# A change to a kernel

A Trainium2 kernel in raw Bass. Each change is traced through the code before it is run; then its result is given, and at the end why.

## The inputs

From the reference program:

~~~python
D_MODEL = 2048
BATCH = 1
SEQ = 256
DEPTH = 1
EPS = 1e-6
SSD_WIDTH = D_MODEL // 2
SSD_HEAD_DIM = 64
SSD_HEADS = SSD_WIDTH // SSD_HEAD_DIM
SSD_GROUPS = 2
SSD_STATE = 128
SSD_CONV = 4
SSD_CHUNK = 128
ATT_WIDTH = D_MODEL - SSD_WIDTH
ATT_HEAD_DIM = 128
ATT_HEADS = ATT_WIDTH // ATT_HEAD_DIM
ATT_KV_HEADS = 4
IDX_HEADS = 16
IDX_HEAD_DIM = 64
IDX_TOPK_MAX = 256
Q_BLOCK = 128
D_FF = 4 * D_MODEL
MIX_WIDTH = SSD_WIDTH + ATT_WIDTH
DT_COL_SCALE = 0.1
N_Z = SSD_WIDTH
N_BC = SSD_GROUPS * SSD_STATE
CONV_CH = SSD_WIDTH + 2 * N_BC
N_DT = SSD_HEADS
N_Q = ATT_HEADS * ATT_HEAD_DIM
N_KV = ATT_KV_HEADS * ATT_HEAD_DIM
N_QI = IDX_HEADS * IDX_HEAD_DIM
N_KI = IDX_HEAD_DIM
N_WI = IDX_HEADS
IN_SIZES = (N_Z, CONV_CH, N_DT, N_Q, N_KV, N_KV, N_QI, N_KI, N_WI)
IN_WIDTH = N_Z + CONV_CH + N_DT + N_Q + 2 * N_KV + N_QI + N_KI + N_WI
N_MIXERS = 4
FOX_HEADS = 16
FOX_HEAD_DIM = D_MODEL // FOX_HEADS
LRU_WIDTH = 2688
LRU_BLOCKS = 16
CONV_WIDTH = 4
LRU_C = 8.0
def setup_inputs(seed=0):
    out = dict(first_inputs(seed))
    for name, value in second_inputs(seed + 1).items():
        if name != "x":
            out[name + "_2"] = value
    return out
def setup_inputs(seed=0):
    import zlib
    import numpy as np
    out = dict(_drawn_inputs(seed))
    spreads = {}
    factors = {'conv_b': 6.945,
     'g_ssd': 12.521,
     'g_q': 8.0,
     'g_k': 8.0,
     'g_kidx': 4.6,
     'g_mlp': 3.274,
     'fox_b_f_2': 24.48,
     'norm_g_2': 8.0}
    for name, (base, spread) in spreads.items():
        noise = np.random.default_rng([zlib.crc32(name.encode()), seed]).standard_normal(out[name].shape)
        drawn = base * np.exp(spread * noise) if base else spread * noise
        out[name] = __import__('jax').numpy.asarray(drawn.astype(out[name].dtype))
    for name, factor in factors.items():
        out[name] = (out[name] * factor).astype(out[name].dtype)
    return out
~~~

## The kernel

This version passes the check below. Parts that the changes do not touch are left out, as marked.

~~~python
from contextlib import ExitStack
import concourse.bass as bass
from concourse import mybir
P = 128
TOK = 256
NT = TOK // P
D = 2048
KT = D // P
EPS = 1e-6
NEG = -1e30
SSD_W, HEADS_S, HD_S, GROUPS, STATE, TAPS = 1024, 16, 64, 2, 128, 4
HPG = HEADS_S // GROUPS
CONV_CH = SSD_W + 2 * GROUPS * STATE
HEADS_A, KV_A, HD = 8, 4, 128
HEADS_I, HD_I = 16, 64
# ... lines 16 to 21 left out
C_V = C_K + KV_A * HD
C_QI = C_V + KV_A * HD
# ... lines 24 to 27 left out
HEADS_F = 16
F = 4 * D
HALF = F // 2
UP = HALF // 512
DOWN = D // 512
HT = HALF // P
# ... lines 34 to 36 left out
ALU = mybir.AluOpType
# ... lines 38 to 43 stand in the diff
    ctx = ExitStack()
    with ctx:
        def sem(name):
            return ctx.enter_context(nc.semaphore(name))
        def sb(name, shape, dt=F32):
            return ctx.enter_context(nc.sbuf_tensor(name, shape, dt))
        X = sb("X", [P, NT, D])
# ... lines 51 to 60 stand in the diff
            end = start
            for layer in layers:
                at = start
                for name, shape, dt in layer:
                    T[name] = nc.alloc_sbuf_tensor_at(name, shape, dt, offset=at)
                    size = 2 if dt == BF16 else 4
                    for n in shape[1:]:
                        size *= n
                    at += -(-size // 32) * 32
                end = max(end, at)
            assert end <= nc.sbuf_usable_end
            return end
        T = {}
# ... lines 74 to 80 stand in the diff
                            ("BM", [P, NT, GROUPS * STATE], F32), ("Y", [P, NT, SSD_W], F32),
# ... lines 82 to 88 stand in the diff
                    [("ST", [P, GROUPS, 512], F32)])
        at = region(at, [("U", [P, CONV_CH // P, TAPS - 1 + TOK], F32)],
                    [("Q", [P, NT, HEADS_A * HD], F32), ("K", [P, NT, KV_A * HD], F32)],
                    [("Z", [P, NT, SSD_W], F32)])
        at = region(at, [("QI", [P, HEADS_I // 2, TOK], F32), ("R", [P, 2, 512], F32)],
                    [("QT", [P, HEADS_A, TOK], F32), ("KTt", [P, KV_A, TOK], F32)])
        at = region(at, [("KI2", [P, NT, 2 * HD_I], F32), ("KIT", [P, TOK], F32), ("SC", [P, 3 * P], F32),
                         ("WK", [P, TOK], F32), ("GT", [P, TOK], F32), ("EQ", [P, TOK], F32),
# ... lines 97 to 104 stand in the diff
        region(at, [("FV", [P, NT, D], F32), ("PTf", [P, HEADS_F, 3 * P], F32), ("Lf", [P, 2, 3 * P], F32),
                    ("FS", [P, 10, NT * HEADS_F], F32), ("FB", [P, HEADS_F], F32),
                    ("NCB", [P, NT, HEADS_F], BF16), ("NC", [P, NT, 3 * HEADS_F], F32),
                    ("NCT", [3 * HEADS_F, TOK], BF16), ("OH", [3 * HEADS_F, HEADS_F], BF16),
# ... lines 109 to 120 stand in the diff
        bank = [ctx.enter_context(nc.psum_tensor(f"bank{i}", [P, 512], F32)) for i in range(8)]
        acc = [[bank[0], bank[1]], [bank[2], bank[3]]]
        side = bank[4:8]
        raw_landed = [sem(f"raw_landed{i}") for i in range(4)]
        hi_ready = sem("hi_ready")
        lo_ready = sem("lo_ready")
        chunk_used = sem("chunk_used")
        acc_freed = [[sem(f"acc_freed{p}{b}") for b in range(2)] for p in range(2)]
        side_full = [sem(f"side_full{i}") for i in range(4)]
        side_free = [sem(f"side_free{i}") for i in range(4)]
        x_landed = [sem(f"x_landed{i}") for i in range(4)]
        g_landed = sem("g_landed")
        narrow_landed = sem("narrow_landed")
        narrow_high = sem("narrow_high")
        narrow_low = sem("narrow_low")
        g1_landed = sem("g1_landed")
        vec_landed = sem("vec_landed")
        gs_landed = sem("gs_landed")
        fb_landed = sem("fb_landed")
        consts_ready = sem("consts_ready")
        pool_order = sem("pool_order")
        dve_order = sem("dve_order")
        act_order = sem("act_order")
        sum_ready = sem("sum_ready")
# ... lines 145 to 151 stand in the diff
        hl_ready = sem("hl_ready")
        out_stored = sem("out_stored")
        x_final = sem("x_final")
        step = {n: sem(n) for n in (
            "ki_var", "ki_std", "ki_rows", "scores_used",
            "qk_var", "qk_std", "qk_normed", "logits_ready", "exp_ready", "probs_ready",
# ... lines 158 to 165 stand in the diff
               ("k", C_K), ("q", C_Q), ("q", C_Q + 512),
# ... lines 167 to 173 left out
        B_WOUT, O_WOUT = B_WIN + len(WIN), O_WIN + len(WIN)
        B_M1, O_M1 = B_WOUT + DOWN, O_WOUT + DOWN
        B_HALF, O_HALF = UP + 2 * DOWN, UP + DOWN
        B_FOX, O_FOX = B_M1 + 2 * B_HALF, O_M1 + 2 * O_HALF
        B_FOUT, O_FOUT = B_FOX + len(FOX), O_FOX + len(FOX)
        B_M2, O_M2 = B_FOUT + DOWN, O_FOUT + DOWN
# ... lines 180 to 182 left out
        def use(name):
            uses[name] = (len(uses) % 4, len(uses) // 4)
# ... lines 185 to 210 left out
        for h in range(HEADS_F):
            FOX_AT[FOX_S + 2 * h].append(("S", 1, h))
# ... lines 213 to 218 stand in the diff
            for u in MIX_AT[n]:
                use(u)
# ... lines 221 to 226 left out
        for n in range(8):
            use(("xt", 3, n))
        def score_heads(g):
# ... lines 230 to 236 stand in the diff
        def wait_full(eng, name):
            b, n = uses[name]
            eng.wait_ge(side_full[b], n + 1)
        def wait_emptied(eng, name):
            b, n = uses[name]
            eng.wait_ge(side_free[b], n + 1)
        def wait_free(eng, name):
            b, n = uses[name]
            if n:
                eng.wait_ge(side_free[b], n)
        def full(ins, name):
            ins.then_inc(side_full[uses[name][0]], 1)
        def free(ins, name):
            ins.then_inc(side_free[uses[name][0]], 1)
# ... lines 251 to 257 left out
        def _(sp):
            def chunk(w, b, j, k0, col):
                if not (isinstance(b, int) and b == 0):
                    sp.wait_ge(chunk_used, 4 * b + j - 3)
                src = w[k0 * P:(k0 + 4) * P, col].rearrange("(k p) n -> p k n", p=P)
                sp.dma_start(raw[:, j, :, :], src).then_inc(raw_landed[j], 16)
            def panel(w, b, k0, col):
                for j in range(4):
                    chunk(w, b, j, k0 + 4 * j, slice(col, col + 512))
# ... lines 267 to 281 stand in the diff
                                chunk(w_a, b + 2 * i + s, j, 4 * j,
                                      bass.ds(half * HALF + 512 * (2 * i + s), 512))
                    panel(w_a, b + UP - 1, 0, half * HALF + 512 * (UP - 1))
# ... lines 285 to 327 stand in the diff
                pool.memset(t[:, :], 0.0).then_inc(pool_order, 1)
            def causal_select(t):
                for c in (0, 2 * P):
                    last = pool.affine_select(out=t[:, c:c + P], in_=t[:, c:c + P], compare_op=ALU.is_ge,
                                              fill=NEG, base=0, pattern=[[-1, P]], channel_multiplier=1)
                return last
            pool.memset(ident[:, :], 0.0).then_inc(pool_order, 1)
            causal(FMm)
            pool.memset(U[:, :, 0:TAPS - 1], 0.0).then_inc(pool_order, 1)
# ... lines 337 to 346 left out
            pool.dma_start(PR[0:48, :], conv_w[0].rearrange("j (i p) -> (j i) p", p=P)).then_inc(vec_landed, 16)
# ... lines 348 to 353 stand in the diff
            pool.dma_start(GS[:, :], g_ssd[0].unsqueeze(0).broadcast_to([P, SSD_W])).then_inc(gs_landed, 16)
# ... lines 355 to 371 left out
        def _(act):
            order = [0]
            def after(ins):
                order[0] += 1
                ins.then_inc(act_order, 1)
                act.wait_ge(act_order, order[0])
            def hi(b, j):
                act.wait_ge(raw_landed[j], landed(b, j))
                act.activation(wh[:, j, :, :], raw[:, j, :, :], ACT.Copy).then_inc(hi_ready, 1)
# ... lines 381 to 383 left out
            def take_quarter(m, q):
# ... lines 385 to 393 stand in the diff
                hi(b, 0)
# ... lines 395 to 444 left out
            def mlp(b0, o0, u0, which):
                def relu(u, o_par, k, b):
                    if k == 0:
                        act.wait_ge(chunk_used, 4 * b + 4)
                    act.wait_ge(hl_ready, 2 * u + k + 1)
                    act.activation(RB[:, k, :], acc[o_par][k][:, :], ACT.Relu)\
                       .then_inc(acc_freed[o_par][k], 1)
                def high(u, k, tile):
                    act.wait_ge(sq_ready, 2 * u + k + 1)
                    act.activation(hh[:, tile, :], RB[:, k, :].rearrange("p (f t) -> p f t", f=2), ACT.Copy)\
                       .then_inc(hh_ready, 1)
                def hidden(j, u, o_par, b, tile0):
                    if j < 2:
                        relu(u, o_par, j, b)
                    if j in (1, 2):
                        k = j - 1
                        at = tile0 + 2 * k
                        high(u, k, slice(at, at + 2) if isinstance(at, int) else bass.ds(at, 2))
                for half in range(2):
                    b, o, u = b0 + half * B_HALF, o0 + half * O_HALF, u0 + half * UP
                    for j in range(2 if half else 3, 4):
                        hi(b, j)
                    with act.Fori(0, UP // 2 - 1) as i:
                        for s in (1, 2):
                            for j in range(4):
                                hi(b + 2 * i + s, j)
                                hidden(j, u + 2 * i + s - 1, (o + s - 1) % 2, b + 2 * i + s - 1,
                                       4 * (2 * i + s - 1))
                    for j in range(4):
                        hi(b + UP - 1, j)
                        hidden(j, u + UP - 2, (o + UP - 2) % 2, b + UP - 2, 4 * (UP - 2))
                    for n in range(DOWN):
                        for j in range(8):
                            hi(b + UP + 2 * n + j // 4, j % 4)
                            if n == 0 and j < 3:
                                hidden(j, u + UP - 1, (o + UP - 1) % 2, b + UP - 1, 4 * (UP - 1))
                            if which == 4 and half == 0 and n == 0 and 3 <= j < 7:
                                squares(3, j - 3)
                            if half == 1 and n > 0 and j == 3:
                                squares(which, n - 1)
                            if half == 1 and n > 0 and j == 5 and which == 1:
                                take_quarter(2, n - 1)
                    last = b + UP + 2 * DOWN
# ... lines 488 to 502 stand in the diff
                    if t < NT - 1 or q < 3:
# ... lines 504 to 506 left out
            def dt_logs(T, asked, told):
                act.wait_ge(asked, 1)
                act.activation(T[:, 2, :], T[:, 1, :], ACT.Exp).then_inc(told, 1)
                act.wait_ge(asked, 2)
                act.activation(T[:, 4, :], T[:, 3, :], ACT.Ln).then_inc(told, 1)
# ... lines 512 to 553 left out
            def mix_side(n):
# ... lines 555 to 563 left out
                if n == 10:
                    wait_full(act, ("rbc", 0))
# ... lines 566 to 572 stand in the diff
                    act.activation(DTS[:, 8, 0:16], VB[:, 16:32], ACT.Exp).then_inc(step["dt_b"], 1)
# ... lines 574 to 738 left out
        def _(dve):
            order = [0]
            def after(ins):
                order[0] += 1
# ... lines 743 to 749 stand in the diff
                dve.wait_ge(xh_ready, sem_n)
                bk = side_bank(name)[:, :]
                dst = slice(2 * n, 2 * n + 2)
                ins = dve.tensor_tensor(XL[:, dst, :].rearrange("p k t -> p (k t)"), bk,
                                        XH[:, dst, :].bitcast(F32).rearrange("p k t -> p (k t)"), ALU.subtract)
                free(ins, name)
# ... lines 756 to 762 left out
            def inverse_root(m, n):
# ... lines 764 to 777 stand in the diff
                    low_quarter(m, 2)
# ... lines 779 to 786 stand in the diff
# ... lines 787 to 789 left out
            def log1p_exp(T, ready, done, n0):
                dve.wait_ge(done, n0 + 1)
                dve.tensor_scalar(T[:, 3, :], T[:, 2, :], 1.0, None, ALU.add).then_inc(ready, 1)
# ... lines 793 to 802 left out
            def add_panel(o, b, q, dst, scale=None, first=False):
                dve.wait_ge(chunk_used, 4 * b + 4)
                cols = slice(512 * q, 512 * q + 512)
                for t in range(NT):
# ... lines 807 to 809 left out
                    elif scale is not None:
                        ins = dve.scalar_tensor_tensor(out=dst[:, t, cols], in0=src, scalar=scale[:, t:t + 1],
# ... lines 812 to 870 left out
            def mlp(b0, o0, u0, dst, m):
# ... lines 872 to 886 left out
                for half in range(2):
# ... lines 888 to 890 left out
                    with dve.Fori(0, UP // 2 - 1) as i:
                        for s in (1, 2):
                            for j in range(4):
                                lo(b + 2 * i + s, j)
                                hidden(j, u + 2 * i + s - 1, (o + s - 1) % 2, i + (o + s - 1) // 2 + 1,
# ... lines 896 to 903 stand in the diff
                            lo(b + UP + 2 * n + j // 4, j % 4)
# ... lines 905 to 907 left out
                            if n > 0 and j == 1:
                                add_panel(o + UP + n - 1, b + UP + 2 * n - 1, n - 1, dst, scale,
# ... lines 910 to 921 stand in the diff
# ... lines 922 to 927 left out
            def summed(o):
                for t in range(NT):
                    dve.wait_ge(acc_freed[o % 2][t], o // 2 + 1)
                dve.engine_nop().then_inc(sum_ready, 1)
# ... lines 932 to 936 left out
            def narrow_rows(m):
# ... lines 938 to 943 left out
                free(ins, ("narrow_rows", m))
# ... lines 945 to 951 stand in the diff
                dve.tensor_scalar(SQS[:, 0:2], SQS[:, 0:2], 1.0 / HD_I, EPS, ALU.mult, ALU.add)\
# ... lines 953 to 1183 left out
                dve.tensor_tensor(T[:, 7, :], T[:, 6, :], T[:, 5, :], ALU.subtract).then_inc(step["lf_ready"], 1)
# ... lines 1185 to 1194 left out
                dve.tensor_tensor(p2, p2, p1, ALU.subtract).then_inc(step["nc_ready"], 1)
# ... lines 1196 to 1204 left out
            def fox_side(n):
# ... lines 1206 to 1217 left out
                if n >= 18 and n % 2 == 0:
                    attn_probs(1, (n - 18) // 2, Lf, FST)
# ... lines 1220 to 1239 stand in the diff
                for j in range(4):
# ... lines 1241 to 1259 left out
            for n in range(DOWN):
                for j in range(4):
# ... lines 1262 to 1265 left out
                            attn_low(h)
# ... lines 1267 to 1275 stand in the diff
            for k in range(2):
                dve.memset(RB[:, k, :], 0.0).then_inc(hl_ready, 1)
# ... lines 1278 to 1291 left out
            def fox_panel(q):
                cols, o = slice(512 * q, 512 * q + 512), O_FOUT + q
# ... lines 1294 to 1317 stand in the diff
                                                   op0=ALU.mult, op1=ALU.add)
# ... lines 1319 to 1325 stand in the diff
                ins.then_inc(step["hb_gained"], 1)
# ... lines 1327 to 1331 left out
            for n in range(DOWN):
                for j in range(4):
                    if n or j >= 2:
                        lo(B_FOUT + n, j)
                    if n == 0 and j >= 2:
# ... lines 1337 to 1366 stand in the diff
            mlp(B_M2, O_M2, 2 * UP, HB, 3)
# ... lines 1368 to 1372 left out
            dve.wait_ge(step["hb_gained"], 4)
            for q in range(4):
                cols = slice(512 * q, 512 * q + 512)
                for t in range(NT):
                    ins = dve.scalar_tensor_tensor(out=X[:, t, cols], in0=HB[:, t, cols], scalar=rstd[:, 5, t:t + 1],
# ... lines 1378 to 1380 left out
        def _(pe):
            def acc_wait(o, n=None):
                n = o // 2 if n is None else n
                if not (isinstance(n, int) and n == 0):
# ... lines 1385 to 1391 stand in the diff
                        sh, sl = (z[:, k0 + kk, t * P:(t + 1) * P] for z in (h, l))
                        mh, ml = wh[:, j, kk, :], wl[:, j, kk, :]
                        pe.matmul(o, sh, mh, start=first and kk == 0, stop=False)
                        pe.matmul(o, sh, ml, start=False, stop=False)
# ... lines 1396 to 1403 stand in the diff
                        mh, ml = XH[:, k0 + kk, :], XL[:, k0 + kk, :]
                        pe.matmul(o, sh, mh, start=first and kk == 0 and f % 2 == 0, stop=False,
                                  skip_group_check=True)
                        pe.matmul(o, sh, ml, start=False, stop=False, skip_group_check=True)
# ... lines 1408 to 1421 stand in the diff
                if not late:
                    turn_quarter(m, 0)
                    turn_quarter(m, 1)
# ... lines 1425 to 1432 stand in the diff
                    if not late and j < 2:
# ... lines 1434 to 1443 left out
            def mlp(m, b0, o0, u0):
                for half in range(2):
                    b, o, u = b0 + half * B_HALF, o0 + half * O_HALF, u0 + half * UP
                    if half == 0:
                        first_panel(cols, m, b, o)
                    else:
                        panel(cols, b, o)
                    with pe.Fori(0, UP // 2 - 1) as i:
                        for s in (1, 2):
                            for k in range(2):
                                pe.wait_ge(acc_freed[(o + s) % 2][k], i + (o + s) // 2)
                            for j in range(4):
                                cols(b + 2 * i + s, j, (o + s) % 2, j == 0, j == 3, 4 * j)
                    panel(cols, b + UP - 1, o + UP - 1)
                    for n in range(DOWN):
                        on = o + UP + n
                        acc_wait(on)
                        for j in range(8):
                            if n == 0:
                                pe.wait_ge(hl_ready, 2 * (u + j) + 4)
                            rows(b + UP + 2 * n + j // 4, j % 4, on % 2, j == 0, j == 7, 4 * j, hh, hl)
                            if half == 1 and m == 1 and n > 0 and j == 3:
                                turn_quarter(2, n - 1)
# ... lines 1467 to 1503 left out
            def turn4(name, blocks):
                for i, blk in enumerate(blocks):
                    mm = pe.transpose(side_bank(name)[:, i * P:(i + 1) * P], blk, ident[:, :])
                return mm
            def fill(name):
# ... lines 1509 to 1515 stand in the diff
                    o = bk[0:h.shape[2], 0:TOK]
                    for k in range(KT):
                        pe.matmul(o, h[:, k, :], XH[:, k, :], start=k == 0, stop=False)
                        pe.matmul(o, h[:, k, :], XL[:, k, :], start=False, stop=False)
                        mm = pe.matmul(o, l[:, k, :], XH[:, k, :], start=False, stop=k == KT - 1)
                elif kind == "narrow_rows":
                    m = name[1]
                    src = FTT if m else SMT
                    wait_emptied(pe, ("narrow", m))
                    w = src.shape[0]
                    for t in range(NT):
                        mm = pe.transpose(bk[:, t * w:(t + 1) * w], src[:, t * P:(t + 1) * P], ident[0:w, 0:w])
                elif kind == "rbc":
                    pe.wait_ge(step["rs_ready"], 1 if name[1] == 0 else 2)
                    for t in range(NT):
# ... lines 1531 to 1538 stand in the diff
                elif kind == "score":
                    if name[1] == 0:
                        wait_emptied(pe, "ki")
                    mm = index_scores(name[1])
# ... lines 1543 to 1615 left out
                else:
                    pe.wait_ge(step["nc_ready"], 1)
                    for t in range(NT):
                        mm = pe.transpose(bk[0:3 * HEADS_F, t * P:(t + 1) * P], NC[:, t, :], ident[:, :])
                full(mm, name)
            def side_work(plan, n):
# ... lines 1622 to 1627 stand in the diff
                    panel(cols if kind in TFORM else rows, B_WIN + n, O_WIN + n, MIX_AT, 4 * n)
# ... lines 1629 to 1676 left out
~~~

## The check

Each version is built for the chip and then run in the instruction-level simulator with its race detector on. The run must end, and the outputs must be finite and agree with the reference within bounds. A version can fail by a data race, a semaphore race, a deadlock, NaN or inf, wrong values, a read of memory that it has not written, or a refusal by the build. The simulator fills memory that was never written with NaN and refuses most reads of bytes that still belong to an earlier tile. The race detector takes semaphore waits and drains, with what follows from them, as order. Queue order serves between TensorE's matmuls and transposes, except in the row-tile case below; on another engine it does not order a compute instruction's write after an earlier compute instruction's read, whatever the distance. It also counts as data races, when nothing orders them, two engines on one PSUM bank and 32-partition quadrant, reads included; two matmuls from different row tiles of one tiling mode into one bank and quadrant; and two Pool instructions in which different Q7 cores both read or both write the same 16 partitions, the cores being counted from each operand's start partition. A wait on an engine's compute instruction covers its earlier compute instructions. Most reads of SBUF or PSUM bytes last written under another tensor's name are refused, padding included.

## Change 1, to the kernel above

~~~diff
--- before.py
+++ after.py
@@ -38,6 +38,7 @@
 ACT = mybir.ActivationFunctionType
 AX = mybir.AxisListType.X
 SCALE = HD ** -0.5
+PARAMS = TAPS * 12 + 14
 def hybrid_then_fox(nc, x, g_mix, w_in, conv_w, conv_b, dt_bias, a_log, d_skip, g_ssd, g_q, g_k,
                     g_kidx, w_out, g_mlp, w_up, w_down, norm_g, mlp_w1, mlp_w2, fox_w_in, fox_b_f,
                     fox_w_out, out):
@@ -51,10 +52,11 @@
         XH = sb("XH", [P, KT, TOK], F32R)
         XL = sb("XL", [P, KT, TOK], F32R)
         wh = sb("wh", [P, 4, 4, 512], F32R)
-        G = sb("G", [P, D])
         ident = sb("ident", [P, P])
         junk = sb("junk", [P, 512], BF16)
         ssq = sb("ssq", [P, NT, 4])
+        GR = sb("GR", [KT, P])
+        gT = sb("gT", [P, 4 * KT])
         rstd = sb("rstd", [P, 6, NT])
         arena = -(-nc.sbuf_base // 32) * 32
         def region(start, *layers):
@@ -74,7 +76,7 @@
         arena = region(arena, [("raw", [P, 4, 4, 512], F32)], [("wl", [P, 4, 4, 512], F32R)])
         raw, wl = T["raw"], T["wl"]
         at = region(arena, [("SM", [P, NT, W_SMALL], F32), ("VB", [P, 3 * HEADS_S + HD_I], F32),
-                            ("PR", [TAPS * 12 + 14, P], F32), ("PC", [P, TAPS * 12 + 14], F32),
+                            ("PR", [PARAMS + 3 * KT, P], F32), ("PC", [P, PARAMS], F32),
                             ("SQS", [P, 96], F32), ("DTS", [P, 10, NT * HEADS_S], F32),
                             ("FMm", [P, 3 * P], F32), ("Um", [P, P], F32), ("Vm", [P, P], F32),
                             ("MK", [P, 3 * P], F32), ("CB", [P, NT * GROUPS, P], F32),
@@ -82,7 +84,6 @@
                             ("XD", [P, NT, SSD_W], F32)])
         at2 = region(at, [("E", [P, HEADS_S, P], F32)], [("GS", [P, SSD_W], F32)])
         at3 = region(at2, [("XC", [P, CONV_CH // P, TOK], F32)], [("PTm", [P, HEADS_A, 3 * P], F32)])
-        region(at, [("XN0", [P, NT, D], F32)])
         low = region(at, [("NHm", [P, KT, W_SMALL], F32R)])
         region(low, [("NRm", [P, KT, W_SMALL], F32)], [("NLm", [P, KT, W_SMALL], F32R)])
         at = region(at3, [("RCm", [P, TOK], F32), ("SMT", [W_SMALL, TOK], F32)], [("XDD", [P, SSD_W], F32)],
@@ -97,8 +98,8 @@
                          ("CS", [P, TOK], F32), ("M8", [P, 8], F32)],
                     [("Lm", [P, 4, 3 * P], F32), ("V", [P, NT, KV_A * HD], F32)])
         at = region(arena, [("HB", [P, NT, D], F32)], [("FQ", [P, HEADS_F, TOK], F32)])
-        region(at, [("hh", [P, HT, TOK], F32R), ("hl", [P, HT, TOK], F32R), ("RB", [P, 2, 512], F32)])
-        region(at, [("G1", [P, D], F32), ("HG", [P, NT, D], F32), ("XG", [P, NT, D], F32)])
+        region(at, [("hh", [P, HT, TOK], F32R), ("hl", [P, HT, TOK], F32R), ("RB", [P, 2, 512], F32), ("G", [P, D], F32)])
+        region(at, [("G1", [P, D], F32)])
         at = region(at, [("FK", [P, HEADS_F, TOK], F32)])
         low = region(at, [("NHf", [P, KT, HEADS_F], F32R)])
         region(low, [("NRf", [P, KT, HEADS_F], F32)], [("NLf", [P, KT, HEADS_F], F32R)])
@@ -109,12 +110,12 @@
                     ("FMf", [P, 3 * P], F32), ("Uf", [P, P], F32), ("ONE", [P, P], F32),
                     ("FST", [P, 16], F32), ("RCf", [P, TOK], F32), ("FTT", [HEADS_F, TOK], F32)])
         SM, VB, PR, PC, SQS, DTS, FMm, Um, Vm, MK = (T[n] for n in "SM VB PR PC SQS DTS FMm Um Vm MK".split())
-        CB, BM, Y, XD, E, GS, XC, PTm, XN0, XDD, ST = (T[n] for n in "CB BM Y XD E GS XC PTm XN0 XDD ST".split())
+        CB, BM, Y, XD, E, GS, XC, PTm, XDD, ST = (T[n] for n in "CB BM Y XD E GS XC PTm XDD ST".split())
         U, Q, K, Z, QI, R, QT, KTt, KI2, KIT = (T[n] for n in "U Q K Z QI R QT KTt KI2 KIT".split())
         SC, WK, GT, EQ, CS, M8, Lm, V = (T[n] for n in "SC WK GT EQ CS M8 Lm V".split())
-        HB, FQ, hh, hl, RB, HG, XG, FK, G1, FV, PTf = (T[n] for n in "HB FQ hh hl RB HG XG FK G1 FV PTf".split())
+        HB, FQ, hh, hl, RB, FK, G1, FV, PTf = (T[n] for n in "HB FQ hh hl RB FK G1 FV PTf".split())
         Lf, FS, FB, NCB, NC, NCT, OH, FMf, Uf, ONE = (T[n] for n in "Lf FS FB NCB NC NCT OH FMf Uf ONE".split())
-        FST = T["FST"]
+        FST, G = T["FST"], T["G"]
         narrow = {0: (T["NHm"], T["NRm"], T["NLm"]), 2: (T["NHf"], T["NRf"], T["NLf"])}
         SMT, FTT = T["SMT"], T["FTT"]
         RCm, RCf = T["RCm"], T["RCf"]
@@ -145,7 +146,10 @@
         ssq_ready = sem("ssq_ready")
         var_ready = sem("var_ready")
         std_ready = sem("std_ready")
-        xn_ready = sem("xn_ready")
+        gmix_landed = sem("gmix_landed")
+        gains_ready = sem("gains_ready")
+        piece_high = sem("piece_high")
+        piece_low = sem("piece_low")
         xh_ready = sem("xh_ready")
         sq_ready = sem("sq_ready")
         hh_ready = sem("hh_ready")
@@ -158,8 +162,7 @@
             "oh_ready", "conv_start", "conv_done", "silu_done",
             "dt_a", "dt_b", "adt_ready", "decay_in", "m_ready",
             "st_ready", "z_gated", "y_ready", "yss_ready", "y_var", "y_std",
-            "yn_ready", "skip_ready", "fl_ready", "f_a", "f_b", "lf_ready", "nc_ready", "rs_ready", "hg_ready",
-            "hb_gained")}
+            "yn_ready", "skip_ready", "fl_ready", "f_a", "f_b", "lf_ready", "nc_ready", "rs_ready", "hb_gained")}
         block = ctx.enter_context(nc.Block())
         WIN = [("qi", C_QI), ("qi", C_QI + 512),
                ("xbc", C_XBC), ("xbc", C_XBC + 512), ("xbc", C_XBC + 1024),
@@ -213,6 +216,7 @@
             FOX_AT[FOX_PT + 2 * h].append(("PT", 1, h))
         for h in range(HEADS_F):
             FOX_AT[FOX_O.get(h, 48 if h < 14 else 49)].append(("O", 1, h))
+        use("gmix")
         for n in range(8):
             use(("xt", 0, n))
         for n in sorted(MIX_AT):
@@ -230,7 +234,7 @@
             t, per, n = (0, 4, g) if g < 4 else (1, 2, g - 4)
             return t, per, [n % 2 + 2 * (per * (n // 2) + i) for i in range(per)]
         def ahead(part, b, n):
-            if n > 2:
+            if n > (3 if b == 0 else 2):
                 part(b + n // 4, n % 4)
         def side_bank(name):
             return side[uses[name][0]]
@@ -267,15 +271,12 @@
             def narrow_weights(w, dst, col, width, n0):
                 sp.dma_start(dst[:, :, n0:n0 + width], w[:, col:col + width].rearrange("(k p) n -> p k n", p=P))\
                   .then_inc(narrow_landed, 16)
-            def gain(src, used):
-                sp.wait_ge(xn_ready, 4 * used)
-                sp.dma_start(G[:, :], src.unsqueeze(0).broadcast_to([P, D])).then_inc(g_landed, 16)
-            def mlp(w_a, w_b, b0, next_gain, used):
+            def mlp(w_a, w_b, b0, last_gain=None):
                 for half in range(2):
                     b = b0 + half * B_HALF
                     panel(w_a, b, 0, half * HALF)
-                    if half == 0:
-                        gain(next_gain, used)
+                    if half == 0 and last_gain is not None:
+                        sp.dma_start(G[:, :], last_gain.unsqueeze(0).broadcast_to([P, D])).then_inc(g_landed, 16)
                     with sp.Fori(0, UP // 2 - 1) as i:
                         for s in (1, 2):
                             for j in range(4):
@@ -285,43 +286,49 @@
                     for n in range(DOWN):
                         for m in range(2):
                             panel(w_b, b + UP + 2 * n + m, half * HT + 16 * m, 512 * n)
+            def x_part(q, c0, width):
+                cols = slice(c0, c0 + width)
+                sp.dma_start(X[:, :, cols], x[0].rearrange("(t p) n -> p t n", p=P)[:, :, cols])\
+                  .then_inc(x_landed[q], 16)
             for q in range(4):
-                cols = slice(512 * q, 512 * q + 512)
-                sp.dma_start(X[:, :, cols], x[0].rearrange("(t p) n -> p t n", p=P)[:, :, cols])\
-                   .then_inc(x_landed[q], 16)
-                sp.dma_start(G[:, cols], g_mix[0:1, cols].broadcast_to([P, 512])).then_inc(x_landed[q], 16)
-                if q < 3:
-                    chunk(w_in[0], 0, q, 4 * q, slice(C_QI, C_QI + 512))
-            chunk(w_in[0], 0, 3, 12, slice(C_QI, C_QI + 512))
+                if q == 0:
+                    x_part(0, 0, 256)
+                    x_part(0, 256, 256)
+                else:
+                    x_part(q, 512 * q, 512)
+                for kk in range(4):
+                    k = 4 * q + kk
+                    sp.dma_start(raw[:, q, kk, :], w_in[0][k * P:(k + 1) * P, C_QI:C_QI + 512])\
+                      .then_inc(raw_landed[q], 16)
             for n in range(1, len(WIN)):
                 for j in range(4):
                     chunk(w_in[0], B_WIN + n, j, 4 * j, slice(WIN[n][1], WIN[n][1] + 512))
                     if n == 1 and j == 1:
-                        wait_full(sp, ("xt", 0, 7))
                         narrow_weights(w_in[0], narrow[0][1], C_KI, W_KW, 0)
                         narrow_weights(w_in[0], narrow[0][1], C_DT, HEADS_S, W_KW)
-                if n == 1:
-                    gain(g_mlp[0], 1)
             for n in range(DOWN):
                 panel(w_out[0], B_WOUT + n, 0, 512 * n)
-            mlp(w_up[0], w_down[0], B_M1, norm_g[0, 0], 2)
+            mlp(w_up[0], w_down[0], B_M1)
             for n, (kind, col) in enumerate(FOX):
                 panel(fox_w_in[0], B_FOX + n, 0, col)
                 if n == 0:
                     narrow_weights(fox_w_in[0], narrow[2][1], 3 * D, HEADS_F, 0)
-                    gain(norm_g[0, 2], 3)
             for n in range(DOWN):
                 panel(fox_w_out[0], B_FOUT + n, 0, 512 * n)
                 if n == 0:
                     sp.dma_start(G1[:, :], norm_g[0, 1].unsqueeze(0).broadcast_to([P, D])).then_inc(g1_landed, 16)
-            mlp(mlp_w1[0], mlp_w2[0], B_M2, norm_g[0, 3], 4)
+            mlp(mlp_w1[0], mlp_w2[0], B_M2, norm_g[0, 3])
             for q in range(4):
                 sp.wait_ge(x_final, q + 1)
                 sp.dma_start(out[0].rearrange("(t p) n -> p t n", p=P)[:, :, 512 * q:512 * q + 512],
                              X[:, :, 512 * q:512 * q + 512]).then_inc(out_stored, 16)
             sp.wait_ge(out_stored, 64)
         def landed(b, j):
-            return 16 * (b + 1)
+            return 16 * (b + 4)
+        def split(b, j):
+            return 4 * b + j - 3
+        def x_arrived(eng, q, part=1):
+            eng.wait_ge(x_landed[q], 16 * (part + 1) if q == 0 else 16)
         @block.gpsimd
         def _(pool):
             def causal(t):
@@ -348,6 +355,9 @@
             pool.dma_start(PR[48:60, :], conv_b[0].rearrange("(i p) -> i p", p=P)).then_inc(vec_landed, 16)
             pool.dma_start(PR[60:61, :], g_q[0:1]).then_inc(vec_landed, 16)
             pool.dma_start(PR[61:62, :], g_k[0:1]).then_inc(vec_landed, 16)
+            for i, v in enumerate((g_mlp[0], norm_g[0, 0], norm_g[0, 2])):
+                pool.dma_start(PR[PARAMS + KT * i:PARAMS + KT * (i + 1), :], v.rearrange("(k p) -> k p", p=P))\
+                    .then_inc(vec_landed, 16)
             for c, n, v in ((0, 16, dt_bias), (16, 16, a_log), (32, 16, d_skip), (48, 64, g_kidx)):
                 pool.dma_start(VB[:, c:c + n], v[0].unsqueeze(0).broadcast_to([P, n])).then_inc(vec_landed, 16)
             wait_full(pool, ("diag", 1, 1))
@@ -385,9 +395,14 @@
                 if m == 1:
                     act.wait_ge(chunk_used, 4 * (B_WOUT + DOWN - 1) + q + 1)
                 for n in (2 * q, 2 * q + 1):
-                    wait_full(act, ("xt", m, n))
-                    act.activation(XH[:, 2 * n:2 * n + 2, :].rearrange("p k t -> p (k t)"),
-                                   side_bank(("xt", m, n))[:, :], ACT.Copy).then_inc(xh_ready, 1)
+                    take_pair(m, n)
+            def take_pair(m, n):
+                wait_full(act, ("xt", m, n))
+                for i in range(2):
+                    k = 2 * n + i
+                    ins = act.activation(XH[:, k, :], side_bank(("xt", m, n))[:, i * TOK:(i + 1) * TOK], ACT.Copy,
+                                         scale=gT[:, m * KT + k:m * KT + k + 1])
+                ins.then_inc(xh_ready, 1)
             def root(m, n):
                 std(var_ready, n, std_ready, rstd[:, m, :], rstd[:, m, :])
             def late_norm(m, b):
@@ -488,15 +503,19 @@
                     if half == 0:
                         hi(last, 0)
                         hi(last, 1)
-            take_quarter(0, 0)
-            hi(0, 0)
-            take_quarter(0, 1)
-            hi(0, 1)
-            take_quarter(0, 2)
-            hi(0, 2)
-            take_quarter(0, 3)
+            def piece(k):
+                act.wait_ge(raw_landed[k // 4], 16 * (k % 4 + 1))
+                act.activation(wh[:, k // 4, k % 4, :], raw[:, k // 4, k % 4, :], ACT.Copy).then_inc(piece_high, 1)
+            act.dma_start(GR[:, :], g_mix[0].rearrange("(k p) -> k p", p=P)).then_inc(gmix_landed, 16)
+            wait_full(act, "gmix")
+            free(act.activation(gT[:, 0:KT], side_bank("gmix")[:, 0:KT], ACT.Copy), "gmix")
+            wait_emptied(act, "gmix")
+            for n in range(8):
+                take_pair(0, n)
+                piece(2 * n)
+                piece(2 * n + 1)
             def first_squares(q):
-                act.wait_ge(x_landed[q], 32)
+                x_arrived(act, q)
                 for t in range(NT):
                     ins = act.activation(junk[:, :], X[:, t, 512 * q:512 * q + 512], ACT.Square,
                                          accum_out=ssq[:, t, q:q + 1])
@@ -566,7 +585,10 @@
                     free(act.activation(RCm[:, :], side_bank(("rbc", 0))[:, 0:TOK], ACT.Copy), ("rbc", 0))
                 if n == 6:
                     wait_full(act, "params")
-                    free(act.activation(PC[:, :], side_bank("params")[:, 0:62], ACT.Copy), "params")
+                    act.activation(gT[:, KT:], side_bank("params")[:, PARAMS:PARAMS + 3 * KT], ACT.Copy)\
+                        .then_inc(gains_ready, 1)
+                    act.wait_ge(gains_ready, 1)
+                    free(act.activation(PC[:, :], side_bank("params")[:, 0:PARAMS], ACT.Copy), "params")
                 if n == 9:
                     std(step["ki_var"], 1, step["ki_std"], SQS[:, 2:4], SQS[:, 0:2])
                 if n == 10:
@@ -743,7 +765,7 @@
                 ins.then_inc(dve_order, 1)
                 dve.wait_ge(dve_order, order[0])
             def lo(b, j):
-                dve.wait_ge(hi_ready, 4 * b + j + 1)
+                dve.wait_ge(hi_ready, split(b, j))
                 dve.tensor_tensor(wl[:, j, :, :], raw[:, j, :, :], wh[:, j, :, :].bitcast(F32), ALU.subtract)\
                    .then_inc(lo_ready, 1)
             def low_xt(name, n, sem_n):
@@ -764,14 +786,22 @@
                 dve.wait_ge(std_ready, n)
                 dve.reciprocal(rstd[:, m, :], rstd[:, m, :]).then_inc(step["rs_ready"], 1)
                 dve.wait_ge(step["rs_ready"], n)
-            def gained(m, q):
-                cols = slice(512 * q, 512 * q + 512)
-                for t in range(NT):
-                    ins = dve.tensor_tensor((HB if m else XN0)[:, t, cols], X[:, t, cols], G[:, cols], ALU.mult)
-                ins.then_inc(xn_ready, 1)
+            def low_pair(m, n):
+                dve.wait_ge(xh_ready, (0, 12, 20, 36)[m] + n + 1)
+                if m:
+                    dve.wait_ge(gains_ready, 1)
+                else:
+                    wait_emptied(dve, "gmix")
+                for i in range(2):
+                    k = 2 * n + i
+                    ins = dve.scalar_tensor_tensor(out=XL[:, k, :],
+                                                   in0=side_bank(("xt", m, n))[:, i * TOK:(i + 1) * TOK],
+                                                   scalar=gT[:, m * KT + k:m * KT + k + 1],
+                                                   in1=XH[:, k, :].bitcast(F32), op0=ALU.mult, op1=ALU.subtract)
+                free(ins, ("xt", m, n))
             def low_quarter(m, q):
                 for n in (2 * q, 2 * q + 1):
-                    low_xt(("xt", m, n), n, (0, 12, 20, 36)[m] + n + 1)
+                    low_pair(m, n)
             def late_norm(m, b, o):
                 lo(b, 0)
                 if m == 1:
@@ -779,8 +809,6 @@
                 add_panel(o, b - 1, 3, X, rstd[:, 1, :] if m == 2 else None)
                 summed(o)
                 lo(b, 1)
-                dve.wait_ge(g_landed, 16 * m)
-                gained(m, 3)
                 lo(b, 2)
                 low_quarter(m, 3)
                 if m == 1:
@@ -896,8 +924,6 @@
                                        4 * (2 * i + s - 1))
                     for j in range(4):
                         lo(b + UP - 1, j)
-                        if m == 3 and half == 0:
-                            fox_added(j)
                         hidden(j, u + UP - 2, (o + UP - 2) % 2, (o + UP - 2) // 2 + 1, 4 * (UP - 2))
                     for n in range(DOWN):
                         for j in range(8):
@@ -910,12 +936,8 @@
                                           m == 3 and half == 0)
                                 if half == 1:
                                     summed(o + UP + n - 1)
-                            if half == 1 and n > 0 and m == 1:
-                                if j == 2:
-                                    dve.wait_ge(g_landed, 16 * 2)
-                                    gained(2, n - 1)
-                                if j == 5:
-                                    low_quarter(2, n - 1)
+                            if half == 1 and n > 0 and m == 1 and j == 5:
+                                low_quarter(2, n - 1)
                             if half == 1 and n > 0 and m == 3 and j == 5:
                                 last_gain(n - 1)
                             if half == 0 and n == 0 and m == 3 and j == 7:
@@ -945,7 +967,7 @@
                 wait_emptied(dve, ("narrow_rows", m))
             def index_keys():
                 narrow_rows(0)
-                dve.wait_ge(vec_landed, 16 * 8)
+                dve.wait_ge(vec_landed, 16 * 11)
                 for t in range(NT):
                     after(dve.tensor_tensor_reduce(KI2[:, t, 0:HD_I], SM[:, t, 0:HD_I], SM[:, t, 0:HD_I], 1.0, 0.0,
                                                    ALU.mult, ALU.add, SQS[:, t:t + 1]))
@@ -1220,20 +1242,14 @@
                 if n == 47:
                     fox_low(0)
                     fox_low(1)
-            def first_quarter(q):
-                dve.wait_ge(x_landed[q], 32)
-                gained(0, q)
-            first_quarter(0)
-            low_quarter(0, 0)
-            lo(0, 0)
-            first_quarter(1)
-            low_quarter(0, 1)
-            first_quarter(2)
-            lo(0, 1)
-            first_quarter(3)
-            low_quarter(0, 2)
-            lo(0, 2)
-            low_quarter(0, 3)
+            def piece(k):
+                dve.wait_ge(piece_high, k + 1)
+                dve.tensor_tensor(wl[:, k // 4, k % 4, :], raw[:, k // 4, k % 4, :],
+                                  wh[:, k // 4, k % 4, :].bitcast(F32), ALU.subtract).then_inc(piece_low, 1)
+            for n in range(8):
+                low_pair(0, n)
+                piece(2 * n)
+                piece(2 * n + 1)
             seen = {}
             prev = None
             for n, (kind, col) in enumerate(WIN):
@@ -1267,9 +1283,6 @@
                     if n and j == 1:
                         add_panel(O_WOUT + n - 1, B_WOUT + n - 1, n - 1, X)
                         summed(O_WOUT + n - 1)
-                    if n and j == 2:
-                        dve.wait_ge(g_landed, 16)
-                        gained(1, n - 1)
                     if n == DOWN - 1 and j >= 2:
                         low_quarter(1, j - 2)
             late_norm(1, B_M1, O_WOUT + 3)
@@ -1294,24 +1307,13 @@
                 dve.wait_ge(ssq_ready, 10 + q)
                 if q == 0:
                     dve.wait_ge(g1_landed, 16)
-                    dve.wait_ge(g_landed, 16 * 3)
                 for t in range(NT):
                     dve.tensor_tensor(HB[:, t, cols], acc[o % 2][t][:, :], G1[:, cols], ALU.mult)\
                        .then_inc(acc_freed[o % 2][t], 1)
-            def both_gains(q):
+            def fox_added(q):
                 cols, o = slice(512 * q, 512 * q + 512), O_FOUT + q
                 for t in range(NT):
                     dve.wait_ge(acc_freed[o % 2][t], o // 2 + 1)
-                    ins = dve.tensor_tensor(HG[:, t, cols], HB[:, t, cols], G[:, cols], ALU.mult)
-                ins.then_inc(step["hg_ready"], 1)
-                dve.wait_ge(step["hg_ready"], q + 1)
-            def residual_gained(q):
-                cols = slice(512 * q, 512 * q + 512)
-                for t in range(NT):
-                    ins = dve.tensor_tensor(XG[:, t, cols], X[:, t, cols], G[:, cols], ALU.mult)
-                after(ins)
-            def fox_added(q):
-                cols = slice(512 * q, 512 * q + 512)
                 for t in range(NT):
                     ins = dve.scalar_tensor_tensor(out=X[:, t, cols], in0=HB[:, t, cols],
                                                    scalar=rstd[:, 4, t:t + 1], in1=X[:, t, cols],
@@ -1319,7 +1321,7 @@
                 ins.then_inc(sum_ready, 1)
             def last_gain(q):
                 dve.wait_ge(ssq_ready, 18 + q)
-                dve.wait_ge(g_landed, 16 * 4)
+                dve.wait_ge(g_landed, 16)
                 cols = slice(512 * q, 512 * q + 512)
                 for t in range(NT):
                     ins = dve.tensor_tensor(HB[:, t, cols], HB[:, t, cols], G[:, cols], ALU.mult)
@@ -1337,30 +1339,17 @@
                         fox_low(j + 4)
                     if n and j == 1:
                         fox_panel(n - 1)
-                        both_gains(n - 1)
-                    if n and j == 2:
-                        residual_gained(n - 1)
-                    if n == 3 and j == 3:
-                        residual_gained(3)
             lo(B_M2, 0)
             mean_square(4, 13).then_inc(var_ready, 1)
             fox_panel(3)
             inverse_root(4, 3)
-            def both(q):
-                cols = slice(512 * q, 512 * q + 512)
-                for t in range(NT):
-                    ins = dve.scalar_tensor_tensor(out=HG[:, t, cols], in0=HG[:, t, cols],
-                                                   scalar=rstd[:, 4, t:t + 1], in1=XG[:, t, cols],
-                                                   op0=ALU.mult, op1=ALU.add)
-                ins.then_inc(xn_ready, 1)
-            both(0)
-            both(1)
+            fox_added(0)
+            fox_added(1)
             low_quarter(3, 0)
             lo(B_M2, 1)
             low_quarter(3, 1)
-            both(2)
-            both_gains(3)
-            both(3)
+            fox_added(2)
+            fox_added(3)
             low_quarter(3, 2)
             lo(B_M2, 2)
             low_quarter(3, 3)
@@ -1385,7 +1374,7 @@
                     for t in range(2):
                         pe.wait_ge(acc_freed[o % 2][t], n)
             def rows(b, j, o_par, first, last, k0, h=XH, l=XL):
-                pe.wait_ge(lo_ready, 4 * b + j + 1)
+                pe.wait_ge(lo_ready, split(b, j))
                 for kk in range(4):
                     for t in range(NT):
                         o = acc[o_par][t][:, :]
@@ -1396,8 +1385,14 @@
                         mm = pe.matmul(o, sl, mh, start=False, stop=last and kk == 3)
                 mm.then_inc(chunk_used, 1)
             def cols(b, j, o_par, first, last, k0):
-                pe.wait_ge(lo_ready, 4 * b + j + 1)
+                opening = isinstance(b, int) and b == 0
+                if not opening:
+                    pe.wait_ge(lo_ready, split(b, j))
                 for kk in range(4):
+                    if opening:
+                        if kk % 2 == 0:
+                            wait_emptied(pe, ("xt", 0, 2 * j + kk // 2))
+                        pe.wait_ge(piece_low, 4 * j + kk + 1)
                     for f in range(4):
                         o = acc[o_par][f // 2][:, TOK * (f % 2):TOK * (f % 2 + 1)]
                         sh, sl = (z[:, j, kk, f * P:(f + 1) * P] for z in (wh, wl))
@@ -1408,14 +1403,16 @@
                         mm = pe.matmul(o, sl, mh, start=False, stop=last and kk == 3, skip_group_check=True)
                 mm.then_inc(chunk_used, 1)
             def turn_quarter(m, q):
-                pe.wait_ge(xn_ready, 4 * m + q + 1)
-                src = (XN0, HB, HB, HG)[m]
+                if m:
+                    pe.wait_ge(sum_ready, 4 * (m - 1) + q + 1)
                 for n in (2 * q, 2 * q + 1):
+                    if m == 0:
+                        x_arrived(pe, q, n % 2)
                     wait_free(pe, ("xt", m, n))
                     bk = side_bank(("xt", m, n))
                     for i in range(4):
                         k, t = 2 * n + i // 2, i % 2
-                        mm = pe.transpose(bk[:, i * P:(i + 1) * P], src[:, t, k * P:(k + 1) * P], ident[:, :])
+                        mm = pe.transpose(bk[:, i * P:(i + 1) * P], X[:, t, k * P:(k + 1) * P], ident[:, :])
                     full(mm, ("xt", m, n))
             def first_panel(form, m, b, o, plan={}):
                 late = m in (1, 2)
@@ -1425,8 +1422,9 @@
                 for j in range(4):
                     if j == 0:
                         acc_wait(o)
-                    wait_emptied(pe, ("xt", m, 2 * j))
-                    wait_emptied(pe, ("xt", m, 2 * j + 1))
+                    if m:
+                        wait_emptied(pe, ("xt", m, 2 * j))
+                        wait_emptied(pe, ("xt", m, 2 * j + 1))
                     form(b, j, o % 2, j == 0, j == 3, 4 * j)
                     if late and j == 1:
                         turn_quarter(m, 3)
@@ -1509,7 +1507,10 @@
                 wait_free(pe, name)
                 bk = side_bank(name)
                 kind = name if isinstance(name, str) else name[0]
-                if kind == "narrow":
+                if kind == "gmix":
+                    pe.wait_ge(gmix_landed, 16)
+                    mm = pe.transpose(bk[:, 0:KT], GR[:, :], ident[0:KT, 0:KT])
+                elif kind == "narrow":
                     m = name[1]
                     pe.wait_ge(narrow_low, m // 2 + 1)
                     h, _, l = narrow[m]
@@ -1531,8 +1532,9 @@
                         mm = pe.matmul(bk[:, t * P:(t + 1) * P], rstd[:, name[1], t:t + 1].broadcast_to([P, P]),
                                        ident[:, :], start=True, stop=True)
                 elif kind == "params":
-                    pe.wait_ge(vec_landed, 16 * 8)
-                    mm = pe.transpose(bk[:, 0:62], PR[:, :], ident[0:62, 0:62])
+                    pe.wait_ge(vec_landed, 16 * 11)
+                    n = PARAMS + 3 * KT
+                    mm = pe.transpose(bk[:, 0:n], PR[:, :], ident[0:n, 0:n])
                 elif kind == "ki":
                     pe.wait_ge(step["ki_rows"], 4)
                     mm = turn4(name, [KI2[:, t, :] for t in range(NT)])
@@ -1622,6 +1624,7 @@
                 for name in plan.get(n, ()):
                     fill(name)
             pe.wait_ge(consts_ready, 1)
+            fill("gmix")
             first_panel(cols, 0, B_WIN, O_WIN, MIX_AT)
             for n, (kind, col) in enumerate(WIN):
                 if n:
~~~

### Trace

1. The diff, in order.
 - `PARAMS = 62` is a new constant.
 - `G` leaves the base area. `GR` [16,128] and `gT` [128,64] join it. `PR` grows to 110 rows, and `PC` keeps 62 columns.
 - `XN0`, `HG` and `XG` go. `G` now follows `hh`, `hl`, `RB` in an arena layer.
 - `xn_ready` and `hg_ready` go. `gmix_landed`, `gains_ready`, `piece_high` and `piece_low` come.
 - `use("gmix")` takes the first side use. `ahead` starts later for b = 0.
 - SP: `gain` goes, X quarter 0 becomes two DMAs, and panel 0 becomes sixteen DMAs, four per `raw_landed[q]`. `landed` is renumbered, and `split` is new.
 - Pool: three more vector DMAs into `PR`.
 - ACT: `take_pair` scales by `gT`; `piece`; the params copy fills `gT`.
 - DVE: `low_pair`, `piece`; `fox_added` moves forward and replaces `both`.
 - PE: `cols` gets opening waits, `turn_quarter` reads `X`, and `gmix` and `params` are widened.

2. Renumbering. Panel 0 no longer increments `hi_ready` or `lo_ready`. `split(1,0)` = 1, `split(1,3)` = 4, `split(2,0)` = 5. The first `hi(1,0)` makes `hi_ready` 1, so these agree. Panel 0 puts 4 × 16 = 64 on each `raw_landed[j]`, and `landed(1,j)` = 80, `landed(2,j)` = 96. `ahead` with b = 0 first runs `part(1,0)` at n = 4, so panel 0 is not split twice. These counts close.

3. Gains. `GR` is written by the ACT-queue DMA and PE waits `gmix_landed` 16, a single DMA. The transpose puts [128,16] in the side bank of use 0. ACT copies it to `gT[:, 0:16]` and frees the bank; ACT and DVE both `wait_emptied("gmix")` before reading `gT`. For m = 1 to 3, `PR` rows 62 to 109 hold the three vectors. Column m*16+k of `gT` is column 62+16(m-1)+k of the transpose, so `g_mlp`, `norm_g[0,0]` and `norm_g[0,2]` go to m = 1, 2, 3. `vec_landed` has 4 + 3 + 4 = 11 DMAs and both printed waits ask for 176, the full total. The later ACT reads follow `gains_ready`, and DVE waits on it too. Every byte of the 110 rows has a writer. This closes.

4. `low_pair` operands. `in0` is one PSUM tensor, `in1` is `XH` in SBUF, and the scalar is [P,1]. The Trainium skill's PSUM page allows one PSUM tensor input to a VectorE instruction. ACT reads the same bank first; DVE waits `xh_ready`, whose increment sits on the second of the two activations, so the bank is not read by both at once. The free comes last, from DVE. For m = 0, n = 0 the threshold is 1, and ACT issues eight pairs with eight increments. This closes.

5. `turn_quarter` from `X`. For m = 1 the waits are `sum_ready` 1 to 4: three `summed` in the W_OUT loop and one in `late_norm`. For m = 2 they are 5 to 8, from half 1 of the first MLP and `late_norm(2, …)`. For m = 3 they are 9 to 12, the four `fox_added`. Does `fox_added` read `HB` too early? It waits `acc_freed` for both t, and these are incremented by the multiplies that write `HB`. `rstd` 4 is ready after `inverse_root(4, 3)`. Is the order a cycle? PE needs sums 9 and 10 for the first two quarters. DVE issues `fox_added(0)` and `(1)` before `low_quarter(3, 0)`, so there is none.

6. `G` in the arena. Its offset past `HB` is 32 + 32 + 4 = 68 KiB. The DMA comes after `panel(w_a, B_M2, 0, …)`, whose last chunk waits `chunk_used` 4·B_M2, so all fox output panels have been multiplied by then. `last_gain` waits `g_landed` 16, which now has one DMA. Some lines sizing the fox layer are left out; no printed access to bytes under `G` is left open. The space falls in the base by about 8 KiB and grows in one layer by as much.

7. X quarter 0. The lines are `x_part(0, 0, 256)` and `x_part(0, 256, 256)`, both `.then_inc(x_landed[q], 16)` on `x_landed[0]`, with no wait between them. PE, in `turn_quarter(0, 0)`, calls `x_arrived(pe, 0, 0)` for n = 0: `wait_ge(x_landed[0], 16)`. Can only the first DMA supply that 16? The Trainium skill's DMA page says that a DMA's increments come from engines that finish independently, that completion is not FIFO per issuing engine, and that two DMAs in flight sharing one semaphore can fill each other's count. The first DMA could be at 12 and the second at 4. The transposes of columns 0 to 255 would then read bytes still in flight. Nothing else orders that read.

8. Does the wait for 32 rescue it? For n = 1, `x_arrived(pe, 0, 1)` asks 32, the full total, but it comes after the n = 0 transposes. `first_squares` asks the full total as well, on another engine. The n = 0 wait stays open.

9. Panel 0 pieces. SP issues four DMAs on `raw_landed[q]`, kk = 0 to 3, again with no wait between. ACT `piece(k)` waits `16 * (k % 4 + 1)`: 16 for k = 0, 32 for k = 1, 48 for k = 2, 64 for k = 3. Only the last of each four is a full total. For k = 0 the 16 can come partly from the DMAs of k = 1 to 3; a middle trip, k = 6, asks 48 of the 64 on `raw_landed[1]` and has the same form. DVE reads the same `raw` after `piece_high`, so it inherits the gap. Could the chunk reuse form be the same? There `chunk` waits `chunk_used` before the next DMA on that semaphore, so at most one is in flight. The printed order does not cover the new form.

10. Remaining places. `cols` at b = 0 waits `piece_low` 4j+kk+1 and the pair 2j+kk//2, which is block k//2; this matches. The deleted `wait_full(sp, ("xt", 0, 7))` guarded the `XN0` bytes under `NRm`, and `XN0` is gone. `use("gmix")` and `fill("gmix")` both come first, so side uses and fills agree.

11. Weighing. Counts, gains, banks and `sum_ready` hold. The open fault is a partial wait on a semaphore shared by several DMAs in flight: first at `x_landed[0]` ≥ 16 on PE, and also at `raw_landed[0]` ≥ 16 on ACT. It exists on every schedule, as a wait that different increments can meet, even where the bytes happen to arrive in time. The underlying stale read is only possible, so it ranks below. The forecast is a semaphore race; the residual chance of passing lies in the detector accepting DMAs of one queue as finishing in order.

Verdict before the run: it fails with a semaphore race (chance of passing: 20 in 100).

### Result

The version failed with a semaphore race.

~~~text
SemaphoreRace: PE (I-5185) waits for semaphore $119 x_landed0 >= 16, which can be met by SP (I-123) (incremented it to 16) and also by SP (I-124) (incremented it to 32): on hardware the wait may pass after either.
~~~

## Trying a fix

Step 7 found it: PE's wait for `x_landed0` >= 16 can be met by SP (I-123), taking it to 16, or by SP (I-124), taking it to 32, the two halves of X quarter 0. Step 9's `piece(k)` waits on `raw_landed` share the slip, so both get separate semaphores.

~~~diff
--- before.py
+++ after.py
@@ -124,4 +124,7 @@
         side = bank[4:8]
         raw_landed = [sem(f"raw_landed{i}") for i in range(4)]
+        piece_landed = [sem(f"piece_landed{i}") for i in range(12)]
+        def piece_sem(k):
+            return raw_landed[k // 4] if k % 4 == 3 else piece_landed[3 * (k // 4) + k % 4]
         hi_ready = sem("hi_ready")
         lo_ready = sem("lo_ready")
@@ -130,5 +133,5 @@
         side_full = [sem(f"side_full{i}") for i in range(4)]
         side_free = [sem(f"side_free{i}") for i in range(4)]
-        x_landed = [sem(f"x_landed{i}") for i in range(4)]
+        x_landed = [sem(f"x_landed{i}") for i in range(5)]
         g_landed = sem("g_landed")
         narrow_landed = sem("narrow_landed")
@@ -294,5 +297,5 @@
                 if q == 0:
                     x_part(0, 0, 256)
-                    x_part(0, 256, 256)
+                    x_part(4, 256, 256)
                 else:
                     x_part(q, 512 * q, 512)
@@ -300,5 +303,5 @@
                     k = 4 * q + kk
                     sp.dma_start(raw[:, q, kk, :], w_in[0][k * P:(k + 1) * P, C_QI:C_QI + 512])\
-                      .then_inc(raw_landed[q], 16)
+                      .then_inc(piece_sem(k), 16)
             for n in range(1, len(WIN)):
                 for j in range(4):
@@ -325,9 +328,11 @@
             sp.wait_ge(out_stored, 64)
         def landed(b, j):
-            return 16 * (b + 4)
+            return 16 * (b + 1)
         def split(b, j):
             return 4 * b + j - 3
         def x_arrived(eng, q, part=1):
-            eng.wait_ge(x_landed[q], 16 * (part + 1) if q == 0 else 16)
+            eng.wait_ge(x_landed[q], 16)
+            if q == 0 and part:
+                eng.wait_ge(x_landed[4], 16)
         @block.gpsimd
         def _(pool):
@@ -505,5 +510,5 @@
                         hi(last, 1)
             def piece(k):
-                act.wait_ge(raw_landed[k // 4], 16 * (k % 4 + 1))
+                act.wait_ge(piece_sem(k), 16)
                 act.activation(wh[:, k // 4, k % 4, :], raw[:, k // 4, k % 4, :], ACT.Copy).then_inc(piece_high, 1)
             act.dma_start(GR[:, :], g_mix[0].rearrange("(k p) -> k p", p=P)).then_inc(gmix_landed, 16)
~~~

Each opening wait now has one DMA that can meet it. The fourth piece of a block keeps `raw_landed[q]`, and panel 1 adds to it only after `chunk_used`, so `landed(1, j)` is 32. ACT waits for both X halves before squaring. Thirteen more semaphores should fit. A second fault hidden by the first, likely in the arena or in left-out waits, is the main risk. Chance of passing: 70 in 100.

The patched version passed the check.

The pass bears out the split of `x_landed[0]`; the patched version was not run on a chip. The patch cures the fault: each partial wait now has a DMA of its own, and the two halves and the sixteen pieces still overlap. It gives up no part of the change and costs thirteen semaphores. No run tested the `piece_sem` hunks alone, so they rest on the same rule, not on a message.

## Why change 1 failed

The Trainium skill's DMA page gives the rule: each DMA's increments come from engines that finish independently, so a second DMA in flight can fill the first one's count. In the earlier kernel X and G also shared `x_landed[q]`, but the printed waits asked 32, the full total. On a chip such a wait could let stale bytes be read; the page records such reads on trn2.

The trace in hindsight. The forecast before the run was right. Step 7 decided it, and step 8 holds as well: the wait for 32 comes after the first transposes.

Step 6 errs in "grows in one layer by as much": the base loses 8192 bytes of `G` and gains 512 for `GR` and 256 for `gT`, so it falls by 7424, while the layer grows by 8192. Nothing depended on it.

Step 6 also errs in "Some lines sizing the fox layer are left out": the kernel and the diff together print them all, and by those sizes the layer ends 83808 bytes into the arena, below `G` at 86016, so its conclusion holds. Step 1 calls `gmix` widened, but that kind is new. Step 10 rests partly on the left-out size `W_SMALL`.

The result settles the doubt in step 11 for the `x_landed` pair: the detector does not accept two DMAs of one queue as finishing in order. Step 9's second fault is sound by the same rule, was not reported, and is absent from the patched version.

To carry over. When a load is split into several DMAs on one semaphore, check every wait that asks less than the full total while more than one of them can be in flight: order of issue on one queue does not tell which DMA met it.
